# A change to a kernel

A Trainium2 kernel in raw Bass. Each change is traced through the code before it is run; then its result is given, and at the end why.

## The inputs

From the reference program:

~~~python
D_MODEL = 1024
BATCH = 1
SEQ = 512
DEPTH = 2
DEC_BATCH = 8
DEC_SEQ = 8
PAST_LEN = 4096
PAGE_SIZE = 128
N_A_LAYERS = DEPTH // 2
N_B_LAYERS = DEPTH - N_A_LAYERS
SSM_GROUP_WIDTH = 16
SSM_GROUPS = D_MODEL // SSM_GROUP_WIDTH
SSM_STATE = 64
SSM_CHUNK = 128
DT_MIN = 0.001
DT_MAX = 0.1
N_HEADS = 16
HEAD_DIM = 64
N_KV = 4
HEADS_PER_KV = N_HEADS // N_KV
N_BRANCH = 3
CMP_BLOCK = 32
CMP_STRIDE = 16
CMP_HIDDEN = 256
SEL_BLOCK = 64
N_SELECT = 16
WINDOW = 512
Q_BLOCK = 128
ATTN_SCALE = HEAD_DIM ** -0.5
FORCE_SCORE = 1e4
NEG_INF = -1e30
TINY = 1e-30
N_EXPERT_GROUPS = 4
EXPERTS_PER_GROUP = 8
N_EXPERTS = N_EXPERT_GROUPS * EXPERTS_PER_GROUP
TOP_K_IN_GROUP = 2
D_EXPERT = 256
MOE_ROW_BLOCK = 128
DEEPNORM_ALPHA = (2 * DEPTH) ** 0.25
DEEPNORM_BETA = (8 * DEPTH) ** -0.25
LN_EPS = 1e-5
kernel_name = 'yoco_s5_nsa_hmoe_step'
~~~

The reference program's inputs, by name, type and shape:

~~~text
x_prompt: float32 [1, 512, 1024]
x_sample: float32 [8, 8, 1024]
state_ssm: float32 [1, 8, 64, 64, 2]
cache_cmp_kv: float32 [320, 128, 2, 4, 64]
cache_slc_kv: float32 [320, 128, 2, 4, 64]
cache_win_kv: float32 [8, 512, 2, 4, 64]
page_table: int32 [8, 32]
a_w_in: float32 [1, 1024, 1024]
a_lambda_re: float32 [1, 64, 64]
a_lambda_im: float32 [1, 64, 64]
a_log_dt: float32 [1, 64]
a_b_re: float32 [1, 64, 64, 16]
a_b_im: float32 [1, 64, 64, 16]
a_c_re: float32 [1, 64, 16, 64]
a_c_im: float32 [1, 64, 16, 64]
a_d: float32 [1, 1024]
a_w_glu: float32 [1, 1024, 2048]
kv_w: float32 [1024, 1536]
cmp_pe: float32 [2, 32, 64]
cmp_w1: float32 [2, 2048, 256]
cmp_w2: float32 [2, 256, 64]
b_w_qg: float32 [1, 1024, 1072]
b_w_o: float32 [1, 1024, 1024]
moe_w_group: float32 [2, 1024, 4]
moe_w_expert: float32 [2, 1024, 32]
moe_w_gate_up: float32 [2, 32, 1024, 512]
moe_w_down: float32 [2, 32, 256, 1024]
ln_g: float32 [2, 2, 1024]
ln_b: float32 [2, 2, 1024]
~~~

## The kernel

This version passes the check below. Parts that the changes do not touch are left out, as marked.

~~~python
from contextlib import ExitStack
import itertools
import numpy as np
import concourse.bass as bass
from concourse import mybir
F32 = mybir.dt.float32
F32R = mybir.dt.float32r
BF16 = mybir.dt.bfloat16
I32 = mybir.dt.int32
U32 = mybir.dt.uint32
ALU = mybir.AluOpType
ACT = mybir.ActivationFunctionType
AX = mybir.AxisListType.X
P = 128
D = 1024
KT = D // P
SEQ = 512
DEC_B, DEC_S = 8, 8
TOK = SEQ + DEC_B * DEC_S
TILES = [(0, 128), (128, 128), (256, 128), (384, 128), (512, 64)]
NT = len(TILES)
PAST, PAGE = 4096, 128
N_POOL = 320
SG, SP_, SW, CH = 64, 64, 16, 8
NCP = SEQ // CH
NC_ = NCP + DEC_B
NH, HD, NKV, HPK = 16, 64, 4, 4
SCALE = HD ** -0.5
CMP_H = 256
# ... lines 30 to 34 left out
NG, EPG, NE, DE = 4, 8, 32, 256
RB = 64
NMORE = (TOK * 2) // (RB + 1)
NBLK = NE + NMORE
NPAIR = NE // 2
NROW = NBLK * RB
# ... lines 41 to 46 stand in the diff
C3 = float(np.float32(TWO_PI - C1 - C2))
INV_2PI = float(np.float32(1 / TWO_PI))
MAGIC = 12582912.0
def bc(ap, shape):
    return ap.to_broadcast(shape)
class Link:
    def __init__(self, eng, sem, base=0):
        self.eng, self.sem, self.n, self.count = eng, sem, base, 0
    def __call__(self, ins):
        ins.then_inc(self.sem, 1)
        self.n = self.n + 1
        self.count += 1
        self.eng.wait_ge(self.sem, self.n)
class Scope:
# ... lines 61 to 68 left out
    def sb(self, name, shape, dt=F32):
        return self.ctx.enter_context(self.nc.sbuf_tensor(f"{self.name}_{name}", shape, dt))
# ... lines 71 to 73 left out
    def handles(nc, names):
        made = [nc.alloc_semaphore(name=n) for n in names]
        Scope.spent.extend(made)
        return made
    def sem(self, name):
        return Scope.handles(self.nc, [f"{self.name}_{name}"])[0]
def recycle(nc, keep=()):
    with nc.Block() as block:
        @block.gpsimd
        def _(pool):
            nc.clear_and_free_semaphores([x for x in Scope.spent if not any(x is y for y in keep)])
    Scope.spent = list(keep)
def constants(nc, ident, jmat, eps):
    with Scope(nc, "const") as s:
        zeroed, made = s.sem("zeroed"), s.sem("made")
        with nc.Block() as block:
            @block.gpsimd
            def _(pool):
                pool.memset(ident[:, :], 0.0).then_inc(zeroed, 1)
                pool.memset(jmat[:, :], 0.0).then_inc(zeroed, 1)
# ... lines 94 to 106 left out
class Region:
    def __init__(self, arena):
        self.arena = arena
    def __call__(self, off, *shape, dt=F32, np_=P):
        n = int(np.prod(shape))
        if dt is BF16:
            assert n % 2 == 0
            v = self.arena[0:np_, off:off + n // 2].bitcast(BF16)
        else:
            v = self.arena[0:np_, off:off + n]
            if dt is not F32:
                v = v.bitcast(dt)
        if len(shape) == 1:
            return v
        names = "abcdef"[:len(shape)]
        return v.rearrange(f"p ({' '.join(names)}) -> p {' '.join(names)}", **dict(zip(names[1:], shape[1:])))
class Split:
    def __init__(self, n, full, used):
        self.n, self.full, self.used = n, full, used
# ... lines 126 to 130 left out
    def done(self, ins):
        ins.then_inc(self.full, 1)
    def all_used(self, eng, jobs):
        if jobs > 0:
            eng.wait_ge(self.used[0], (jobs + 1) // 2)
        if jobs > 1:
            eng.wait_ge(self.used[1], jobs // 2)
# ... lines 138 to 144 stand in the diff
        rho = R(1280, SG, NCP)
        w_x, et = R(5376, KT, D), R(5376, SG, P)
        gt = R(5376, 8, 2, 8, NCP)
        xT, uc = R(13568, KT, CH, NC_), R(13568, SG, NC_)
        xin = R(18176, 2, D)
        zero, hs, th = R(18176, D), R(19200, DEC_B, SG), R(19712, DEC_B, SG)
# ... lines 151 to 157 left out
        tk = [R(off, CH * NC_) for off in (47560, 37120)]
        yc = [R(off, CH, 8, SW) for off in (18176, 19200, 37696)]
        ho, d, cidx = R(46912, DEC_B + 1, SG), R(47488, KT), R(47496, NCP)
        uT = R(GT_S5, KT, CH * NC_)
        gT = R(GT_S5, KT, NC_, CH)
        at = [24832]
        def place(*shape):
            at[0] += int(np.prod(shape))
# ... lines 166 to 173 stand in the diff
        sn, sh, mag = place(9, 64), place(9, 64), place(9, 64)
        t20 = place(20, 2, 64)
# ... lines 176 to 190 stand in the diff
        GB = 7
        NB = -(-SG // GB)
        Q = 8
        TURN_BACK = 2
# ... lines 195 to 197 left out
        def v_jobs_of(q):
            return -(-(Q * q + Q) // GB)
        def x_rows(i):
# ... lines 201 to 223 stand in the diff
                    sp.wait_ge(used, NTURN + 2 * m + 2)
                    sp.dma_start(u_dram[P * m:P * m + P, :], uT[:, m, :]).then_inc(u_stored, 16)
                sp.wait_ge(u_stored, 16 * KT)
                for st in range(CH):
                    sp.dma_start(uc[SW * st:SW * st + SW, :, :],
                                 u_dram.rearrange("(g w) (s c) -> w s g c", w=SW, s=CH)[:, st]).then_inc(uc_in, 16)
# ... lines 230 to 239 left out
                sp.dma_start(uT, u_dram.rearrange("(k p) t -> p k t", p=P)).then_inc(u_back, 16)
                sp.dma_start(R(5376, 4, 2 * D), w_src[:, 0:4]).then_inc(glu_in[0], 16)
                sp.wait_ge(ho_ready, 1)
                sp.dma_start(R(33024, 2, 2 * D), w_src[:, 4:6]).then_inc(glu_in[1], 16)
                sp.dma_start(x[:, 0:4, :], A["x_prompt"][0].rearrange("(i p) d -> p i d", p=P)).then_inc(x_in, 16)
                sp.dma_start(x[0:64, 4, :], A["x_sample"].rearrange("b t d -> (b t) d")).then_inc(x_in, 16)
                sp.dma_start(h_out, ho).then_inc(h_stored, 16)
                sp.wait_ge(y_full, 8)
                sp.dma_start(R(24832, 2, 2 * D), w_src[:, 6:8]).then_inc(glu_in[2], 16)
                sp.wait_ge(h_stored, 16)
            @block.gpsimd
            def _(pool):
                pool.iota(cidx, pattern=[[1, NCP]], base=0, channel_multiplier=0,
                          allow_small_or_imprecise_dtypes=True).then_inc(cidx_made, 1)
                pool.wait_ge(full, NTURN)
# ... lines 255 to 262 stand in the diff
                    n = TILES[i][1]
                    act.wait_ge(full, job + 1)
                    src = bank[job % 4][:, :].rearrange("p (k t) -> p k t", k=4)[:, :, 0:n].rearrange("p k (c s) -> p k c s", s=CH)
                    dst = xT[:, 4 * h:4 * h + 4, :, 16 * i:16 * i + n // CH].rearrange("p k s c -> p k c s")
# ... lines 267 to 273 stand in the diff
                    nc.scalar.activation(mag[:, k, :], a1, ACT.Exp, scale=float(k)).then_inc(trig, 1)
                for job in range(4):
                    x_turned(job)
                act.wait_ge(ang_ready, 1)
                nc.scalar.activation(sn, ang, ACT.Sin).then_inc(trig, 1)
                nc.scalar.activation(sh, ang, ACT.Sin, scale=0.5).then_inc(trig, 1)
                for job in range(4, NTURN):
                    x_turned(job)
                for job in range(NTURN, NJOB):
                    m, h = (job - NTURN) // 2, (job - NTURN) % 2
                    act.wait_ge(full, job + 1)
# ... lines 285 to 325 left out
            def _(v):
                link = Link(v, dve)
                v.wait_ge(dt_ready, 1)
                v.tensor_scalar(a1, lr, dt[:, 0:1], None, ALU.mult).then_inc(a_ready, 1)
# ... lines 330 to 340 left out
                v.engine_nop().then_inc(ang_ready, 1)
# ... lines 342 to 345 left out
                v.wait_ge(trig, 11)
# ... lines 347 to 383 left out
                for i in range(4):
                    dst = x1 if i < 2 else y1
# ... lines 386 to 389 left out
                for i in range(4):
                    dst = x2 if i < 2 else y2
# ... lines 392 to 597 left out
class Norm:
    def __init__(self, nc, A, R, s, layer, which, ident, x, xT, base, turn_bank, logit_bank, router):
        self.nc, self.A, self.layer, self.which, self.ident, self.x, self.xT = nc, A, layer, which, ident, x, xT
        at = [base]
        def place(*shape):
            n = int(np.prod(shape))
            at[0] += n + n % 2
            return R(at[0] - n - n % 2, *shape)
# ... lines 606 to 662 left out
    def turned(self, act, i):
# ... lines 664 to 681 left out
def glu(nc, A, R, x, ident, w_in, x_in, weights, x_dram):
    with Scope(nc, "glu") as s:
# ... lines 684 to 689 left out
        full, sig, used, fused = (s.sem(n) for n in names)
# ... lines 691 to 695 left out
        with nc.Block() as block:
# ... lines 697 to 748 left out
            def _(pe):
                def turned(k):
# ... lines 751 to 791 left out
DST_OFF = FREE + 96
WT_OFF = FREE + 112
# ... lines 794 to 799 left out
def route(nc, R, name, ident, weights, loaded, lgt_off):
    with Scope(nc, name) as s:
        rt, rt_more = R(RT_OFF, NPAIR, dt=I32), R(RT_MORE_OFF, NMORE, dt=I32, np_=RB)
        be, more = R(BE_OFF, NMORE, dt=I32), R(MORE_OFF, 1, dt=I32)
        dst, wt = R(DST_OFF, NT, 2, dt=I32), R(WT_OFF, 2, NT)
        at = [XT_OFF]
        def place(*shape, dt=F32, np_=P):
            n = int(np.prod(shape))
            n += n % 2
            if at[0] < FREE and at[0] + n > FREE:
                at[0] = MOE_FREE + TOK
            at[0] += n
            return R(at[0] - n, *shape, dt=dt, np_=np_)
# ... lines 813 to 820 left out
        tri, ones = place(P), place(P)
# ... lines 822 to 832 left out
        made, logit, dve, exp_in, exp_out, ohs, ranked, placed, listed = (
            s.sem(n) for n in ("made", "logit", "dve", "exp_in", "exp_out", "ohs", "ranked", "placed", "listed"))
# ... lines 835 to 969 left out
        self.A, self.layer = A, layer
# ... lines 971 to 984 left out
        A, layer = self.A, self.layer
        sp.dma_start(router[:, :, 0:NG], A["moe_w_group"][layer].rearrange("(k p) n -> p k n", p=P)).then_inc(self.router_in, 16)
        sp.dma_start(router[:, :, NG:], A["moe_w_expert"][layer].rearrange("(k p) n -> p k n", p=P)).then_inc(self.router_in, 16)
def experts(nc, R, name, ident, weights, x_dram, y_rows):
    with Scope(nc, name) as s:
        rt = R(RT_OFF, NPAIR, dt=I32)
        at = [XT_OFF]
        def place(*shape, dt=F32):
            n = int(np.prod(shape))
            at[0] += n
            return R(at[0] - n, *shape, dt=dt)
# ... lines 996 to 999 left out
        at[0] = MOE_FREE
        idx = [place(2, dt=I32) for _ in range(2)]
# ... lines 1002 to 1005 left out
        x_in = [s.sem(f"x_in{i}") for i in range(2)]
        y_out = [s.sem(f"y_out{i}") for i in range(2)]
        gather_go, own_wait = s.sem("gather_go"), s.sem("own_wait")
        idx_ready, x_turned, xT_ready, gu_done, sg_ready, h_ready, h_turned, hT_ready, dn_done, y0_ready, y1_ready = (
            s.sem(n) for n in ("idx_ready", "x_turned", "xT_ready", "gu_done", "sg_ready", "h_ready", "h_turned", "hT_ready",
                               "dn_done", "y0_ready", "y1_ready"))
# ... lines 1012 to 1018 left out
        with nc.Block() as block:
# ... lines 1020 to 1088 left out
            def _(v):
                def rows(i, q):
# ... lines 1091 to 1127 left out
def more_experts(nc, A, R, name, layer, ident, weights, x_dram, y_rows):
    with Scope(nc, name) as s:
        rt_more = R(RT_MORE_OFF, NMORE, dt=I32, np_=RB)
        be, more = R(BE_OFF, NMORE, dt=I32), R(MORE_OFF, 1, dt=I32)
        at = [MOE_FREE]
        def place(*shape, dt=F32, np_=RB):
            n = int(np.prod(shape))
            at[0] += n
            return R(at[0] - n, *shape, dt=dt, np_=np_)
        xg, xgT, idx = place(D), place(KT, RB, np_=P), place(2, dt=I32)
# ... lines 1138 to 1140 left out
        w_in, x_in, y_out, gather_go, idx_ready, x_turned, xT_ready, gu_done, sg_ready, h_ready, h_turned, hT_ready, dn_done, y_ready = (
            s.sem(n) for n in ("w_in", "x_in", "y_out", "gather_go", "idx_ready", "x_turned", "xT_ready", "gu_done", "sg_ready",
                               "h_ready", "h_turned", "hT_ready", "dn_done", "y_ready"))
# ... lines 1144 to 1152 left out
        with nc.Block() as block:
# ... lines 1154 to 1209 left out
            def _(v):
                def body(b, first):
# ... lines 1212 to 1224 left out
                    for n in range(2):
                        v.tensor_copy(y[:, 512 * n:512 * n + 512], BY[n][0:RB, :]).then_inc(y_ready, 1)
                if_more(v, None, body)
            @block.scalar
            def _(act):
                def body(b, first):
# ... lines 1231 to 1233 left out
                    nc.scalar.activation(sg, BG[0:RB, 0:DE], ACT.Silu).then_inc(sg_ready, 1)
# ... lines 1235 to 1237 left out
                    nc.scalar.copy(hT.rearrange("p k t -> p (k t)"), BH[:, 0:2 * RB]).then_inc(hT_ready, 1)
                if_more(act, None, body)
def combine(nc, A, R, name, layer, ident, x, y_rows, outs=None, next_in=None):
    with Scope(nc, name) as s:
        dst, wt = R(DST_OFF, NT, 2, dt=I32), R(WT_OFF, 2, NT)
        yg = R(MOE_FREE, NT, 2, D)
        y_in = [s.sem(f"y_in{i}") for i in range(NT)]
        weighed, joined = s.sem("weighed"), s.sem("joined")
# ... lines 1246 to 1248 left out
        with nc.Block() as block:
# ... lines 1250 to 1258 left out
            def _(pool):
                for i, (t0, n) in enumerate(TILES):
                    for k in range(2):
                        pool.indirect_dma_start(out=yg[0:n, i, k, :], out_offset=None, in_=y_rows,
                                                in_offset=bass.IndirectOffsetOnAxis(ap=dst[0:n, i, k:k + 1], axis=0)).then_inc(y_in[i], 16)
# ... lines 1264 to 1297 left out
            @block.tensor
            def _(pe):
                if outs is None:
# ... lines 1301 to 1325 stand in the diff
                 "rows_moved", "diff_made", "x_ready", "mm_done", "mid_moved", "summed", "hid_ready", "out_done", "out_moved", "pe_summed", "pe_chain",
                 "pb", "pb_moved", "zeroed", "w_hi_made", "w_sum_made", "w_split", "w_used", "step_done", "gather_go", "own_wait",
                 "spare_zeroed", "spare_out")
        (pages_in, slc_pages_in, iota_made, rows_made, rows_ready, w2_in, pe_in, idx_ready, turned, hi_moved,
         rows_moved, diff_made, x_ready, mm_done, mid_moved, summed, hid_ready, out_done, out_moved, pe_summed, pe_chain,
         pb, pb_moved, zeroed, w_hi_made, w_sum_made, w_split, w_used, step_done, gather_go, own_wait,
         spare_zeroed, spare_out) = (s.sem(n) for n in names)
        w_in = [s.sem(f"w_in_{n}") for n in ("k", "v")]
        raw_in = [s.sem(f"raw_in{i}") for i in range(4)]
        stored = [s.sem(f"stored{i}") for i in range(2)]
        cache = A["cache_cmp_kv"].rearrange("n (i s) k g d -> (n i) (s k g d)", s=8)
        NU = 2 * DEC_B
        def jobs_of(sp_, first, bias, last):
            kinds = []
            if not (last and sp_ + AHEAD >= 8):
# ... lines 1341 to 1360 left out
        def for_units(eng, unit):
# ... lines 1362 to 1370 left out
            unit(NU - 1, 1, DEC_B - 1, last=True)
        with nc.Block() as block:
            @block.gpsimd
            def _(pool):
                def gather(u, b, first=False):
                    for i in range(4):
# ... lines 1377 to 1383 stand in the diff
                            pool.wait_ge(turned, 16 * u - 8 + 8 * part)
                            pool.sem_inc(gather_go, 1)
                        for h in range(2):
                            i = 2 * part + h
                            pool.indirect_dma_start(out=raw[:, part, h, :], out_offset=None, in_=cache,
                                                    in_offset=bass.IndirectOffsetOnAxis(ap=idx[:, i:i + 1], axis=0)).then_inc(raw_in[i], 16)
                pool.iota(pi[:, :], pattern=[[0, 1]], base=0, channel_multiplier=1).then_inc(iota_made, 1)
# ... lines 1391 to 1397 left out
            def _(sp):
                pt = A["page_table"]
                w1_rows = A["cmp_w1"].rearrange("k (t p) h -> p k t h", p=P)
                with nc.allow_non_contiguous_dma(reason="page numbers, four bytes each"):
                    for g in range(0, 16, 2):
                        src = pt.rearrange("b (h g) -> g (b h)", g=16)[g].partition_broadcast(8)
                        sp.dma_start(raw1[8 * g:8 * g + 8, :], src).then_inc(pages_in, 16)
                    sp.dma_start(w1[:, :, :], w1_rows[:, 0]).then_inc(w_in[0], 16)
# ... lines 1406 to 1416 stand in the diff
                with sp.Fori(0, DEC_B) as b:
                    sp.wait_ge(out_moved, 2 * b + 2 * DEC_B + 2)
                    sp.dma_start(cv_dram[bass.ds(b, 1)].rearrange("o p n -> p (o n)"), made[:, :, :].rearrange("p a n -> p (a n)")).then_inc(stored[1], 16)
# ... lines 1420 to 1423 left out
            def _(pe):
# ... lines 1425 to 1427 left out
                def turn(before, b2, kv, of_unit, st):
# ... lines 1429 to 1431 left out
                    if before is not None:
# ... lines 1433 to 1438 left out
                    ins.then_inc(turned, 1)
# ... lines 1440 to 1464 left out
                def unit(u, kv, b, first=False, bias=False, swap=False, fresh=False, last=False):
                    parity = parity_of(u)
                    for sp_ in range(8):
                        if (first or fresh) and sp_ % 2 == 0:
                            pe.wait_ge(w_split, 4 * kv + sp_ // 2 + 1)
                        kinds = jobs_of(sp_, first, bias, last)
                        def job(i):
                            kind, gp = kinds[i]
                            b2 = bank_of(parity, sp_, i, first, bias, last)
                            before = job_before(u, sp_, i, first, bias, last)
# ... lines 1475 to 1482 left out
                        r, at = sp_ % NR, 0
                        for n, (var, m) in enumerate(itertools.product(range(3), range(2))):
                            if m == 0 and var < 2:
                                pe.wait_ge(x_ready, 16 * u + 2 * sp_ + 1 + var)
                            if sp_ == 0 and not first:
                                if var == 0:
                                    pe.wait_ge(mid_moved, 2 * u - 1 + m)
# ... lines 1490 to 1496 stand in the diff
                            elif swap and n == 5 and sp_ % 2 == 1:
                                ins.then_inc(step_done, 1)
                            if n in (0, 1, 2) and at < len(kinds) and (n != 1 or len(kinds) == 3):
# ... lines 1500 to 1507 left out
            def steps_of(sp_, last):
                nxt = sp_ + AHEAD
                return (None if last and nxt >= 8 else nxt), (None if last and nxt > 8 else nxt - 1)
            @block.scalar
            def _(act):
                def move_rows(b2, t, k, e):
                    act.wait_ge(turned, t + 1)
                    if not (isinstance(t, int) and t < 4):
                        act.wait_ge(x_ready, t - 2 - e)
                    for g2 in range(2):
                        src = BT[b2][64 * g2:64 * g2 + 64, :].rearrange("p (q n two) -> p two q n", q=2, two=2)
                        dst = rows[k % 2][64 * e:64 * e + 64].rearrange("p v (q g) n -> p v q g n", g=2)[:, 0:2, :, g2, :]
                        ins = nc.scalar.copy(dst, src)
                    ins.then_inc(rows_moved, 1)
                def odd_hi(n, k):
                    act.wait_ge(rows_moved, 2 * n + 2)
                    nc.scalar.copy(hi[:, k % NR, 0], rows[k % 2][:, 1]).then_inc(hi_moved, 1)
                def diff_hi(n, k):
                    act.wait_ge(diff_made, n + 1)
                    nc.scalar.copy(hi[:, k % NR, 1:3], rows[k % 2][:, 2:4]).then_inc(hi_moved, 1)
                def move_mid(u):
# ... lines 1529 to 1532 left out
                    for m in range(2):
                        act.wait_ge(mm_done, 6 * u + 1 + m)
                        nc.scalar.copy(hid[m][:, :, 0:256:2], BM[m][:, :].rearrange("p (g n) -> p g n", g=NKV)).then_inc(mid_moved, 1)
                def weights_hi(kv, quarter):
                    ts = slice(2 * quarter, 2 * quarter + 2)
                    if quarter == 0:
                        act.wait_ge(w_in[kv], 16)
                    if kv == 1:
                        act.wait_ge(step_done, quarter + 1) if quarter < 3 else act.wait_ge(mm_done, 6 * DEC_B)
                    for var, half in ((2, 0), (1, 8)):
                        nc.scalar.copy(w_hi[:, var, ts], w1[:, half + 2 * quarter:half + 2 * quarter + 2]).then_inc(w_hi_made, 1)
                    act.wait_ge(w_sum_made, 4 * kv + quarter + 1)
                    nc.scalar.copy(w_hi[:, 0, ts], w_sum[:, :, :]).then_inc(w_hi_made, 1)
                def activate(u, kv, gp, m):
# ... lines 1547 to 1549 left out
                    part = hid[m][:, 2 * gp:2 * gp + 2, :]
                    nc.scalar.activation(part, part, ACT.Gelu_apprx_tanh, bias=pe_bias[:, 2 * kv + m:2 * kv + m + 1]).then_inc(hid_ready, 1)
                def unit(u, kv, b, first=False, bias=False, swap=False, fresh=False, last=False):
                    parity = parity_of(u)
                    for sp_ in range(8):
                        kinds = jobs_of(sp_, first, bias, last)
                        nxt, split = steps_of(sp_, last)
                        places = {e: bank_of(parity, sp_, i, first, bias, last) for i, (kind, e) in enumerate(kinds) if kind == "turn"}
                        if nxt is not None:
# ... lines 1559 to 1564 stand in the diff
                            move_rows(places[1], turn_at(u, sp_, 1), nxt, 1)
                            odd_hi(8 * u + nxt, nxt)
                        if sp_ == 0 and not first:
                            for gp in range(2):
# ... lines 1569 to 1577 left out
                with nc.allow_non_contiguous_dma(reason="page numbers, four bytes each"):
                    for g in range(1, 16, 2):
                        src = pt.rearrange("b (h g) -> g (b h)", g=16)[g].partition_broadcast(8)
                        act.dma_start(raw1[8 * g:8 * g + 8, :], src).then_inc(pages_in, 16)
                act.dma_start(w2[:, :, :, :], A["cmp_w2"].rearrange("k (m p) d -> p k m d", p=P)).then_inc(w2_in, 16)
                act.dma_start(peT[:, :, :], A["cmp_pe"]).then_inc(pe_in, 16)
# ... lines 1584 to 1595 left out
            def _(v):
                def differ(n, k):
                    r = rows[k % 2]
                    v.wait_ge(rows_moved, 2 * n + 2)
# ... lines 1600 to 1609 stand in the diff
                        v.wait_ge(stored[kv], 16 * b)
                    if isinstance(b, int) and b == 0 and kv == 1 and gp == 0:
                        v.wait_ge(stored[0], 16 * DEC_B)
                        v.memset(made[96:P, 1, :], 0.0).then_inc(zeroed, 1)
# ... lines 1614 to 1621 left out
                def add(u, half, m):
# ... lines 1623 to 1627 left out
                    v.tensor_tensor(hid[m][:, :, half:256:2], BM[n + m][:, :].rearrange("p (g n) -> p g n", g=NKV),
                                    hid[m][:, :, 0:256:2], ALU.add).then_inc(summed, 1)
                def weights_lo(kv, quarter):
                    ts, n = slice(2 * quarter, 2 * quarter + 2), 4 * kv + quarter
                    if quarter == 0:
                        v.wait_ge(w_in[kv], 16)
                    if n > 0:
                        v.wait_ge(w_split, n)
                    w0, w1_ = w1[:, 2 * quarter:2 * quarter + 2], w1[:, 8 + 2 * quarter:10 + 2 * quarter]
                    v.tensor_tensor(w_sum[:, :, :], w0, w1_, ALU.add).then_inc(w_sum_made, 1)
# ... lines 1638 to 1644 left out
                    v.tensor_tensor(w_lo[:, 0, ts], w_sum[:, :, :], w_hi[:, 0, ts], ALU.subtract).then_inc(w_split, 1)
                chain = Link(v, pe_chain)
                def weigh(kv, part):
                    if part == 0:
                        v.wait_ge(pe_in, 16)
                        v.wait_ge(w_in[kv], 16)
# ... lines 1651 to 1660 left out
                    if part == 1:
                        v.sem_inc(pe_summed, 1)
                        if kv == 0:
                            v.sem_inc(w_used, 1)
                def unit(u, kv, b, first=False, bias=False, swap=False, fresh=False, last=False):
                    parity = parity_of(u)
                    for sp_ in range(8):
# ... lines 1668 to 1679 left out
                        for i, (kind, gp) in enumerate(kinds):
# ... lines 1681 to 1683 left out
                            elif kind == "bias":
                                k = 0 if first else 1
                                v.wait_ge(pb, k + 1)
                                v.tensor_copy(pe_bias[:, 2 * k:2 * k + 2], BT[b2][:, 0:2]).then_inc(pb_moved, 1)
# ... lines 1688 to 1726 left out
A_FREE = GT_OFF + NT * 48 + 16
# ... lines 1728 to 1732 left out
def projections(nc, A, R, outs, gate_dram, first_in):
    with Scope(nc, "proj") as s:
# ... lines 1735 to 1740 left out
        wq_in, full, stored, gates_done = (s.sem(n) for n in ("wq_in", "full", "stored", "gates_done"))
# ... lines 1742 to 1826 left out
def compress_prompt(nc, A, R, ident, pe_bias, rows, ckp, cvp):
    with Scope(nc, "cp") as s:
        NS = 32
        raw = R(A_FREE, 2 * HR, np_=NS)
        xt = R(A_FREE + 2 * HR, 2, 8, NKV, NS)
        w1 = R(A_FREE + 2 * HR + 2048, 2, 16, CMP_H)
        w2 = R(A_FREE + 2 * 2 * HR + 2048, 2, 2, HD)
        hid = R(A_FREE + 2 * 2 * HR + 2304, 2, 2, NKV, NS)
        bank = s.banks()
        raw_in, w_in, turned, moved_a, moved_v, mm_done, hid_ready, out_done, dve = (
# ... lines 1837 to 1897 left out
def attention_masks(nc, R, cm, cma, cm01, nmask, wmask, hsum, forced):
    with Scope(nc, "masks") as s:
        ones, qi, qf = R(A_FREE, P), R(A_FREE + P, P, dt=I32), R(A_FREE + 2 * P, P)
        pi, l_i, cid = (R(A_FREE + 3 * P + 2 * n, 1, dt=I32) for n in range(3))
        lf, gl = R(A_FREE + 3 * P + 6, 1), R(A_FREE + 3 * P + 8, 1)
        li8, nm8 = R(A_FREE + 3 * P + 10, 8), R(A_FREE + 3 * P + 18, 8)
        made, dve = s.sem("made"), s.sem("dve")
# ... lines 1905 to 1940 left out
def prompt_attention(nc, A, R, ident, ckp, cvp, cm, cma, cm01, kt_s, oT):
    with Scope(nc, "pa") as s:
        kv, q = R(KV_OFF, NT, 3, 512), R(Q_OFF, 8, TOK)
        gates = R(GT_OFF, NT, 16, 3)
        at = [A_FREE]
        def place(*shape, np_=P):
            n = int(np.prod(shape))
            at[0] += n + n % 2
            return R(at[0] - n - n % 2, *shape, np_=np_)
# ... lines 1950 to 1958 left out
        psS = [s.ctx.enter_context(nc.psum_tensor(f"pa_s{i}", [P, 2, 512], F32)) for i in range(2)]
        psT = [s.ctx.enter_context(nc.psum_tensor(f"pa_t{i}", [P, 512], F32)) for i in range(2)]
# ... lines 1961 to 2154 left out
def sample_queries(nc, R, gate_dram, gs):
    with Scope(nc, "sq") as s:
        q, qbd = R(Q_OFF, 8, TOK), R(QBD_OFF, DEC_B, 2, P)
        zeroed, done, g_in = s.sem("zeroed"), s.sem("done"), s.sem("g_in")
        with nc.Block() as block:
# ... lines 2160 to 2163 left out
            def _(v):
                v.wait_ge(zeroed, 1)
                for g in range(NKV):
                    gp, g2 = g // 2, g % 2
                    r = slice(64 * g2, 64 * g2 + 64)
                    dst = qbd[r, :, gp, 32 * g:32 * g + 32].rearrange("p b (n l) -> p b n l", n=HPK)
# ... lines 2170 to 2180 left out
def sample_attention(nc, A, R, ident, idx_slc, ck_dram, cv_dram, kt_s, nmask, wmask, hsum, forced, gs, oT, wo_in):
    with Scope(nc, "sa") as s:
        qbd, kv4 = R(QBD_OFF, DEC_B, 2, P), R(KV4_OFF, 3, 512)
        at = [S_FREE]
        def place(*shape, dt=F32):
            n = int(np.prod(shape))
            w = n // 2 if dt is BF16 else n
            w += w % 2
            at[0] += w
            return R(at[0] - w, *shape, dt=dt)
        NS, NB, NPIECE, RAW = 10, 9, 12, 7
        raw = [place(4, 512) for _ in range(RAW)]
# ... lines 2193 to 2209 left out
        psK, psS, psT, C, O = bank[0:2], bank[2:4], bank[4], bank[5], bank[6:8]
# ... lines 2211 to 2601 left out
def attention_out(nc, A, R, x, ident, oT, w_in, weights, x_dram):
    with Scope(nc, "ao") as s:
# ... lines 2604 to 2606 left out
        full, used = s.sem("full"), s.sem("used")
# ... lines 2608 to 2610 left out
        with nc.Block() as block:
# ... lines 2612 to 2620 left out
            def _(pe):
                def product(j):
                    t0, h = TILES[j // 2][0], j % 2
                    if j == 0:
                        pe.wait_ge(w_in, 32)
# ... lines 2626 to 2629 left out
                    ins.then_inc(full, 1)
                def last_product():
# ... lines 2632 to 2637 left out
                    ins.then_inc(full, 1)
# ... lines 2639 to 2652 left out
            def _(act):
                for i in range(NT):
                    if i == 4:
                        act.wait_ge(full, 9)
# ... lines 2657 to 2664 left out
            def _(v):
                link = Link(v, norm.dve)
                for j in range(10):
                    i, h = j // 2, j % 2
                    n = TILES[i][1]
                    v.wait_ge(full, min(j, 8) + 1)
# ... lines 2671 to 2680 left out
OUTS = {"y_prompt": [1, SEQ, D], "y_sample": [DEC_B, DEC_S, D], "h_last": [P, DEC_B + 1, SG],
        "p_cmp": [1, SEQ, 2, NKV, HD], "p_slc": [1, SEQ, 2, NKV, HD], "p_win": [1, SEQ, 2, NKV, HD],
        "s_cmp": [DEC_B, DEC_S, 2, NKV, HD], "s_slc": [DEC_B, DEC_S, 2, NKV, HD], "s_win": [DEC_B, SEQ, 2, NKV, HD]}
def build(nc, A, O):
    def dram(name, shape, dt=F32):
        return nc.dram_tensor(name, shape, dt).ap()
    Scope.spent = []
    with Scope(nc, "all") as s:
        ident, jmat = s.sb("ident", [P, P]), s.sb("jmat", [P, P])
        A["eps"] = s.sb("eps", [P, 1])
        idx_cmp, idx_slc = s.sb("idx_cmp", [P, 4 * DEC_B], I32), s.sb("idx_slc", [P, 8 * DEC_B], I32)
        pe_bias, gates_s = s.sb("pe_bias", [P, 4]), s.sb("gates_s", [P, DEC_B, 3])
# ... lines 2693 to 2705 stand in the diff
            weights = Weights(nc, A, R, layer)
            if layer == 0:
                glu(nc, A, R, x, ident, glu_in, x_in, weights, x_dram)
            else:
                attention(nc, A, O, R, x, ident, idx_slc, pe_bias, gates_s, ck_dram, cv_dram, dram("gates", [DEC_B * DEC_S, NH * 3]), kv_in,
                          weights, x_dram)
            recycle(nc, weights.signals)
            route(nc, R, f"route{layer}", ident, weights, 2 * layer, (LGT_OFF, 43200)[layer])
            experts(nc, R, f"moe{layer}", ident, weights, x_dram, y_rows)
            more_experts(nc, A, R, f"more{layer}", layer, ident, weights, x_dram, y_rows)
            recycle(nc)
            kv_in = Scope.handles(nc, [f"kv_weights{layer}_in"])[0]
            combine(nc, A, R, f"comb{layer}", layer, ident, x, y_rows, next_in=first_kv_weights(A, R, kv_in) if layer == 0 else None,
                    outs=(O["y_prompt"], O["y_sample"]) if layer == 1 else None)
def attention(nc, A, O, R, x, ident, idx_slc, pe_bias, gates_s, ck_dram, cv_dram, gate_dram, kv_in, weights, x_dram):
    at = [XT_OFF]
    def place(*shape):
        at[0] += int(np.prod(shape))
        return R(at[0] - int(np.prod(shape)), *shape)
    projections(nc, A, R, [O[n] for n in ("p_cmp", "p_slc", "p_win", "s_cmp", "s_slc", "s_win")], gate_dram, kv_in)
# ... lines 2726 to 2737 left out
def kernel(**inputs):
# ... lines 2739 to 2751 left out
    arrays, A, O = {}, {}, {}
# ... lines 2753 to 2755 left out
        A[n] = nc.dram_tensor(f"in_{n}", a.shape, _mybir.dt.from_np(a.dtype), kind="ExternalInput").ap()
    for n, shape in OUTS.items():
        O[n] = nc.dram_tensor(f"out_{n}", shape, _mybir.dt.float32, kind="ExternalOutput").ap()
# ... lines 2759 to 2766 left out
~~~

## The check

Each version is built for the chip and then run in the instruction-level simulator with its race detector on. The run must end, and the outputs must be finite and agree with the reference within bounds. A version can fail by a data race, a semaphore race, a deadlock, NaN or inf, wrong values, a read of memory that it has not written, or a refusal by the build. The simulator fills memory that was never written with NaN and refuses most reads of bytes that still belong to an earlier tile. The race detector takes semaphore waits and drains, with what follows from them, as order. Queue order serves between TensorE's matmuls and transposes, except in the row-tile case below; on another engine it does not order a compute instruction's write after an earlier compute instruction's read, whatever the distance. It also counts as data races, when nothing orders them, two engines on one PSUM bank and 32-partition quadrant, reads included; two matmuls from different row tiles of one tiling mode into one bank and quadrant; and two Pool instructions in which different Q7 cores both read or both write the same 16 partitions, the cores being counted from each operand's start partition. A wait on an engine's compute instruction covers its earlier compute instructions. Most reads of SBUF or PSUM bytes last written under another tensor's name are refused, padding included.

## Change 1, to the kernel above

~~~diff
--- before.py
+++ after.py
@@ -41,6 +41,7 @@
 ALPHA = (2 * 2) ** 0.25
 EPS = 1e-5
 ARENA = 52800
+ARENA_AT = 18112
 TWO_PI = 2 * np.pi
 C1 = 6.28125
 C2 = float(np.float32(np.round((TWO_PI - C1) * 2 ** 22) / 2 ** 22))
@@ -138,7 +139,20 @@
 def glu_weights(R):
     at = (5376, 7424, 9472, 11520, 33024, 35072, 24832, 26880)
     return [R(o, 2 * D) for o in at]
-def s5(nc, A, R, ident, jmat, x, u_dram, h_out, glu_in, x_in):
+def s5_inputs(A, R, xt_in, wx_in, par_in):
+    xin, w_x = R(18176, 2, D), R(5376, KT, D)
+    lr, li, ldt = (R(24832 + o, n, np_=64) for o, n in ((0, 64), (64, 64), (128, 1)))
+    b_in, c_in = R(24962, 2, 1024, np_=64), R(27010, 16, 2, 64, np_=64)
+    params = [(lr, A["a_lambda_re"][0]), (li, A["a_lambda_im"][0]),
+              (ldt, A["a_log_dt"].rearrange("o g -> g o")),
+              (b_in[:, 0, :], A["a_b_re"][0].rearrange("g p w -> g (p w)")),
+              (b_in[:, 1, :], A["a_b_im"][0].rearrange("g p w -> g (p w)")),
+              (c_in[:, :, 0, :], A["a_c_re"][0]),
+              (c_in[:, :, 1, :], A["a_c_im"][0])]
+    return ([(dst, src, par_in) for dst, src in params],
+            [(xin[:, i, :], A["x_prompt"][0, 128 * i:128 * i + 128, :], xt_in[i]) for i in range(2)] +
+            [(w_x, A["a_w_in"][0].rearrange("(k p) n -> p k n", p=P), wx_in)])
+def s5(nc, A, R, ident, jmat, x, u_dram, h_out, glu_in, x_in, xt_in, wx_in, par_in):
     with Scope(nc, "s5") as s:
         tab = R(0, 20, 64)
         x1, x2, y1, y2 = (R(off, SG, SW) for off in (1280, 2304, 3328, 4352))
@@ -166,8 +180,8 @@
             return R(at[0] - int(np.prod(shape)), *shape, np_=64)
         lr, li = place(64), place(64)
         ldt, dt = place(1), place(1)
-        b_in, bb = place(2, 1024), place(2, 1024)
-        c_in = place(16, 2, 64)
+        b_in, c_in = place(2, 1024), place(16, 2, 64)
+        bb = place(2, 1024)
         tmp = place(1024)
         a1, th0 = place(64), place(64)
         rnd, ang = place(9, 64), place(9, 64)
@@ -176,15 +190,14 @@
         den, rden, nr, t1, t2, zr, zi = (place(64) for _ in range(7))
         assert at[0] <= 38720
         bank = s.banks()
-        names = ("par_in", "wx_in", "d_in", "dt_ready", "a_ready", "ang_ready", "trig", "dve", "t20_ready", "bb_ready", "turned", "moved", "jdone",
+        names = ("d_in", "dt_ready", "a_ready", "ang_ready", "trig", "dve", "t20_ready", "bb_ready", "turned", "moved", "jdone",
                  "full", "used", "u_stored", "e_ready", "k_full", "k_moved", "et_full", "et_moved", "cidx_made", "zeroed", "angles", "sins",
                  "o_ready", "rho_made", "uc_in", "hs_in", "tt_in", "v_full", "v_moved", "j_full", "j_used", "gs_ready", "hp_ready", "ho_ready",
                  "h_stored", "u_back", "y_full", "y_moved", "yT_full", "yT_used", "skipped", "g_ready", "scanned")
-        (par_in, wx_in, d_in, dt_ready, a_ready, ang_ready, trig, dve, t20_ready, bb_ready, turned, moved, jdone,
+        (d_in, dt_ready, a_ready, ang_ready, trig, dve, t20_ready, bb_ready, turned, moved, jdone,
          full, used, u_stored, e_ready, k_full, k_moved, et_full, et_moved, cidx_made, zeroed, angles, sins,
          o_ready, rho_made, uc_in, hs_in, tt_in, v_full, v_moved, j_full, j_used, gs_ready, hp_ready, ho_ready,
          h_stored, u_back, y_full, y_moved, yT_full, yT_used, skipped, g_ready, scanned) = (s.sem(n) for n in names)
-        xt_in = [s.sem(f"xt_in{i}") for i in range(2)]
         NTURN = 2 * NT
         NJOB = NTURN + 2 * KT
         half = CH * NC_ // 2
@@ -201,23 +214,14 @@
             if i < 4:
                 return A["x_prompt"][0, 128 * i:128 * i + 128, :]
             return A["x_sample"].rearrange("b t d -> (b t) d")
-        LOADS = [(lr, A["a_lambda_re"][0]), (li, A["a_lambda_im"][0]),
-                 (ldt, A["a_log_dt"].rearrange("o g -> g o")),
-                 (b_in[:, 0, :], A["a_b_re"][0].rearrange("g p w -> g (p w)")),
-                 (b_in[:, 1, :], A["a_b_im"][0].rearrange("g p w -> g (p w)")),
-                 (c_in[:, :, 0, :], A["a_c_re"][0]),
-                 (c_in[:, :, 1, :], A["a_c_im"][0])]
         def coef(row):
             return bc(tab[:, row, :].unsqueeze(2), [P, SG, SW])
         with nc.Block() as block:
             @block.sync
             def _(sp):
-                for i in range(NT):
-                    if i >= 2:
-                        sp.wait_ge(full, 2 * (i - 1))
+                for i in range(2, NT):
+                    sp.wait_ge(full, 2 * (i - 1))
                     sp.dma_start(xin[0:TILES[i][1], i % 2, :], x_rows(i)).then_inc(xt_in[i % 2], 16)
-                    if i == 1:
-                        sp.dma_start(w_x, A["a_w_in"][0].rearrange("(k p) n -> p k n", p=P)).then_inc(wx_in, 16)
                 sp.wait_ge(full, NTURN)
                 sp.dma_start(hs, A["state_ssm"]).then_inc(hs_in, 16)
                 for m in range(KT):
@@ -255,8 +259,6 @@
                 pool.memset(zero, 0.0).then_inc(zeroed, 1)
             @block.scalar
             def _(act):
-                for dst, src in LOADS:
-                    act.dma_start(dst, src).then_inc(par_in, 16)
                 act.dma_start(d, A["a_d"]).then_inc(d_in, 16)
                 def x_turned(job):
                     i, h = job // 2, job % 2
@@ -267,7 +269,7 @@
                     for k in range(4):
                         ins = nc.scalar.copy(dst[:, k], src[:, k])
                     ins.then_inc(used, 1)
-                act.wait_ge(par_in, 16 * len(LOADS))
+                act.wait_ge(par_in, 16 * 7)
                 nc.scalar.activation(dt, ldt, ACT.Exp).then_inc(dt_ready, 1)
                 act.wait_ge(a_ready, 1)
                 for k in range(9):
@@ -1301,25 +1303,28 @@
                     for i in range(NT):
                         norm.turn(pe, i)
 HR = 4096
-def compress_cache(nc, A, ident, idx_cmp, idx_slc, pe_bias, ck_dram, cv_dram, spare_rows):
+def compress_cache(nc, A, R, ident, idx_cmp, idx_slc, pe_bias, ck_dram, cv_dram, spare_rows, s5_in):
     with Scope(nc, "cc") as s:
-        raw = Region(s.sb("raw", [P, 4 * HR]))(0, 2, 2, HR)
-        w1 = s.sb("w1", [P, 16, CMP_H])
-        ones = s.sb("ones", [P, 1])
-        raw1, raw2 = s.sb("raw1", [P, 16], I32), s.sb("raw2", [P, 64], I32)
-        pi, p8, p32 = s.sb("pi", [P, 1], I32), s.sb("p8", [P, 1], I32), s.sb("p32", [P, 1], I32)
-        f8, f32_, part_ = s.sb("f8", [P, 1]), s.sb("f32", [P, 1]), s.sb("part", [P, 2])
-        w_hi, w_lo, w_sum = s.sb("w_hi", [P, 3, 8, CMP_H], F32R), s.sb("w_lo", [P, 3, 8, CMP_H], F32R), s.sb("w_sum", [P, 2, CMP_H])
-        pe_sum = w_sum[:, 0]
+        def at(name, off, *shape, dt=F32):
+            return nc.alloc_sbuf_tensor_at(f"cc_{name}", [P, *shape], dt, offset=ARENA_AT + 4 * off)
         NR = 4
         AHEAD = NR - 1
-        hi, lo = s.sb("hi", [P, NR, 3, NKV, P], F32R), s.sb("lo", [P, NR, 3, NKV, P], F32R)
-        rows = [s.sb(f"rows{i}", [P, 4, NKV, P]) for i in range(2)]
-        hid = [s.sb(f"hid{m}", [P, NKV, 256]) for m in range(2)]
-        w2 = s.sb("w2", [P, 2, 2, HD])
-        peT = s.sb("peT", [P, 2, 16])
-        made = s.sb("made", [P, 2, 256])
-        idx = s.sb("idx", [P, 4], I32)
+        lo_a, lo_b = at("lo_a", 0, 2, 3, NKV, P, dt=F32R), at("lo_b", 21760, 2, 3, NKV, P, dt=F32R)
+        lo = [(lo_a, lo_b)[i // 2][:, i % 2] for i in range(NR)]
+        hid = [at(f"hid{m}", 3072 + 1024 * m, NKV, 256) for m in range(2)]
+        w2 = at("w2", 5120, 2, 2, HD)
+        raw = at("raw", 5376, 2, 2, HR)
+        w1, w_sum = at("w1", 24832, 16, CMP_H), at("w_sum", 28928, 2, CMP_H)
+        pe_sum = w_sum[:, 0]
+        w_hi, w_lo = at("w_hi", 29440, 3, 8, CMP_H, dt=F32R), at("w_lo", 35584, 3, 8, CMP_H, dt=F32R)
+        hi = at("hi", 41728, NR, 3, NKV, P, dt=F32R)
+        rows = [at(f"rows{i}", 47872 + 2048 * i, 4, NKV, P) for i in range(2)]
+        made, peT = at("made", 51968, 2, 256), at("peT", 52480, 2, 16)
+        raw1, raw2, idx = at("raw1", 52512, 16, dt=I32), at("raw2", 52528, 64, dt=I32), at("idx", 52592, 8, dt=I32)
+        pi, p8, p32 = (at(n, 52600 + 8 * i, 1, dt=I32) for i, n in enumerate(("pi", "p8", "p32")))
+        f8, f32_, ones = (at(n, 52624 + 8 * i, 1) for i, n in enumerate(("f8", "f32", "ones")))
+        part_ = at("part", 52648, 2)
+        params_in, inputs_in = s5_inputs(A, R, *s5_in)
         bank = s.banks()
         BT, BM = bank[0:2], bank[2:8]
         names = ("pages_in", "slc_pages_in", "iota_made", "rows_made", "rows_ready", "w2_in", "pe_in", "idx_ready", "turned", "hi_moved",
@@ -1377,7 +1382,7 @@
                         if not first:
                             pool.wait_ge(raw_in[i], 16 * u)
                     col = idx_cmp[:, 0:4] if first else idx_cmp[:, bass.ds(4 * b, 4)]
-                    pool.tensor_copy(idx[:, :], col).then_inc(idx_ready, 1)
+                    pool.tensor_copy(idx[:, 0:4], col).then_inc(idx_ready, 1)
                     pool.wait_ge(idx_ready, u + 1)
                     for part in range(2):
                         if not first:
@@ -1406,11 +1411,11 @@
                     for g in range(4):
                         src = pt.rearrange("b (j g) -> g (b j)", g=4)[g].partition_broadcast(32)
                         sp.dma_start(raw2[32 * g:32 * g + 32, :], src).then_inc(slc_pages_in, 16)
-                sp.wait_ge(w_used, 1)
-                sp.dma_start(w1[:, :, :], w1_rows[:, 1]).then_inc(w_in[1], 16)
                 sp.wait_ge(spare_zeroed, 1)
                 sp.wait_ge(raw_in[3], 16)
                 sp.dma_start(spare_rows.rearrange("(b r) n -> r b n", r=RB), bc(hid[0][0:RB, :, :].rearrange("p a n -> p (a n)").unsqueeze(1), [RB, NMORE, D])).then_inc(spare_out, 16)
+                sp.wait_ge(w_used, 1)
+                sp.dma_start(w1[:, :, :], w1_rows[:, 1]).then_inc(w_in[1], 16)
                 with sp.Fori(0, DEC_B) as b:
                     sp.wait_ge(out_moved, 2 * b + 2)
                     sp.dma_start(ck_dram[bass.ds(b, 1)].rearrange("o p n -> p (o n)"), made[:, :, :].rearrange("p a n -> p (a n)")).then_inc(stored[0], 16)
@@ -1490,7 +1495,7 @@
                                 else:
                                     pe.wait_ge(summed, 4 * u - 5 + 2 * var + m)
                             for i, (w, x) in enumerate(((w_hi, hi), (w_hi, lo), (w_lo, hi))):
-                                ins = pe.matmul(BM[n][:, :], w[:, var, sp_, P * m:P * m + P], x[:, r, var, :, :],
+                                ins = pe.matmul(BM[n][:, :], w[:, var, sp_, P * m:P * m + P], (lo[r] if x is lo else x[:, r])[:, var, :, :],
                                                 start=(sp_ == 0 and i == 0), stop=(sp_ == 7 and i == 2))
                             if sp_ == 7:
                                 ins.then_inc(mm_done, 1)
@@ -1559,6 +1564,12 @@
                             move_rows(places[0], turn_at(u, sp_, 0), nxt, 0)
                         if split is not None:
                             diff_hi(8 * u + split, split)
+                        if last and sp_ == 0:
+                            for dst, src, sem in params_in:
+                                act.dma_start(dst, src).then_inc(sem, 16)
+                        if last and sp_ == 5:
+                            for dst, src, sem in inputs_in:
+                                act.dma_start(dst, src).then_inc(sem, 16)
                         if sp_ == 7:
                             move_mid(u)
                         if nxt is not None:
@@ -1600,10 +1611,10 @@
                     v.tensor_tensor(r[:, 2, :, 0:127], r[:, 0, :, 1:128], r[:, 1, :, 0:127], ALU.subtract)
                     v.tensor_tensor(r[:, 3], r[:, 0], r[:, 1], ALU.subtract).then_inc(diff_made, 1)
                     v.wait_ge(hi_moved, 2 * n + 1)
-                    v.tensor_tensor(lo[:, k % NR, 0], r[:, 1], hi[:, k % NR, 0], ALU.subtract).then_inc(x_ready, 1)
+                    v.tensor_tensor(lo[k % NR][:, 0], r[:, 1], hi[:, k % NR, 0], ALU.subtract).then_inc(x_ready, 1)
                 def diff_lo(n, k):
                     v.wait_ge(hi_moved, 2 * n + 2)
-                    v.tensor_tensor(lo[:, k % NR, 1:3], rows[k % 2][:, 2:4], hi[:, k % NR, 1:3], ALU.subtract).then_inc(x_ready, 1)
+                    v.tensor_tensor(lo[k % NR][:, 1:3], rows[k % 2][:, 2:4], hi[:, k % NR, 1:3], ALU.subtract).then_inc(x_ready, 1)
                 def out(b2, kv, of_unit, gp, b):
                     v.wait_ge(out_done, 2 * of_unit + gp + 1)
                     if gp == 0 and not (isinstance(b, int) and b == 0):
@@ -2693,13 +2704,15 @@
         ck_dram, cv_dram = dram("ck", [DEC_B, P, 512]), dram("cv", [DEC_B, P, 512])
         y_rows = dram("y_rows", [NROW, D])
         constants(nc, ident, jmat, A["eps"])
-        compress_cache(nc, A, ident, idx_cmp, idx_slc, pe_bias, ck_dram, cv_dram, y_rows[NE * RB:NROW])
-        recycle(nc)
-        R = Region(s.sb("arena", [P, ARENA]))
+        s5_in = Scope.handles(nc, ["s5_x0_in", "s5_x1_in", "s5_weights_in", "s5_params_in"])
+        s5_in = (s5_in[0:2], s5_in[2], s5_in[3])
+        R = Region(nc.alloc_sbuf_tensor_at("arena", [P, ARENA], F32, offset=ARENA_AT))
+        compress_cache(nc, A, R, ident, idx_cmp, idx_slc, pe_bias, ck_dram, cv_dram, y_rows[NE * RB:NROW], s5_in)
+        recycle(nc, [*s5_in[0], *s5_in[1:]])
         x = R(X_OFF, NT, D)
         glu_in = Scope.handles(nc, [f"glu_weights{i}_in" for i in range(3)])
         x_in = Scope.handles(nc, ["glu_x_in"])[0]
-        s5(nc, A, R, ident, jmat, x, dram("u", [D, TOK]), O["h_last"], glu_in, x_in)
+        s5(nc, A, R, ident, jmat, x, dram("u", [D, TOK]), O["h_last"], glu_in, x_in, *s5_in)
         recycle(nc, [*glu_in, x_in])
         for layer in range(2):
             x_dram = dram(f"x{layer}", [TOK, D])
~~~

### Trace

1. The hunks, in order.
- `ARENA_AT = 18112`: byte offset of the arena.
- `s5_inputs`: builds destination and source lists under the name `arena`. `xin` is at word 18176 (2048 words), `w_x` at 5376 (8192), `lr, li, ldt` at 24832, 24896, 24960, `b_in` at 24962, `c_in` at 27010.
- `s5`: `place` order becomes `b_in, c_in, bb`; `par_in`, `wx_in`, `xt_in` come from outside.
- `s5` Sync: the first two `xin` loads and the `w_x` load go; the loop starts at i = 2. Scalar: the `LOADS` loop goes, the wait is `16 * 7`.
- `compress_cache`: every buffer becomes a `cc_` tensor at a fixed offset over the arena; `lo` splits into `lo_a`, `lo_b`; `raw` is no longer a Region view; `idx` has 8 columns.
- `idx[:, 0:4]` copy; the spare-rows DMA moves ahead of the `w_used` wait; the matmul and Vector lines use `lo[r]`.
- Scalar `unit`: `params_in` DMAs at `last and sp_ == 0`, `inputs_in` DMAs at `last and sp_ == 5`.
- `build`: four semaphores are made early and kept by `recycle`; the arena is placed at `ARENA_AT`.

2. Space. The arena ends at 18112 + 4·52800 = 229312 bytes; a partition has 224 KiB = 229376, so 64 bytes remain. Below it lie, among other things, 16384 bytes of scratch, then `ident` 512, `jmat` 512, `eps` 4, `idx_cmp` 128, `idx_slc` 256, `pe_bias` 16, `gates_s` 96: 1524 bytes, 1580 with each rounded to 32. 16384 + 1580 = 17964, under 18112. The last `cc_` tensor ends at word 52650, inside 52800.

3. Layout in words: `lo_a` 0–3072, `hid` 3072–5120, `w2` 5120–5376, `raw` 5376–21760, `lo_b` 21760–24832, `w1` 24832–28928, `w_sum` –29440, `w_hi` –35584, `w_lo` –41728, `hi` –47872, `rows` –51968, `made` –52480, `peT` –52512, `raw1` –52528, `raw2` –52592, then the small ones in steps of 8. They are disjoint. All offsets are multiples of 4 bytes, so element alignment holds.

4. Do the addresses of `s5_inputs` match `place` in `s5`? `lr` 24832, `li` 24896, `ldt` 24960, `dt` 24961, `b_in` 24962–27010, `c_in` 27010–29058, `bb` after. They match, and both sides use the name `arena`, so the reads in `s5` find bytes written under their own name. Seven parameter DMAs give 112 = `16 * 7`. `xt_in[0]`, `xt_in[1]`, `wx_in` each get the same first 16, and all four survive `recycle`.

5. `lo[r]`: `(lo_a, lo_b)[i // 2][:, i % 2]` has shape [P, 3, NKV, P], and `[:, var, :, :]` gives the same [P, 4, 128] operand in F32R. `k % NR` indexes a Python list; `nxt` and `split` come from `sp_ + AHEAD`, which are Python integers. `x is lo` picks the list correctly.

6. The parameter DMAs cover words 24832–29058 on partitions 0–63. That is all of `w1` and the first 130 words of `w_sum`, hence also `pe_sum = w_sum[:, 0]`. They issue on Scalar at `sp_ == 0` of unit 15. Who last read these bytes? Scalar's `weights_hi(1, ·)`, Vector's `weights_lo(1, ·)` and `weigh(1, ·)`, and the bias job that raises `pb`. `weights_hi(1, ·)` and `weights_lo(1, ·)` belong to the swap to kv = 1, around units 7 and 8; `weigh(1, ·)` and the bias job come earlier, in unit 1. TensorE waits `pe.wait_ge(w_split, 4 * kv + sp_ // 2 + 1)` in the fresh unit, up to 8, and `w_split` rides on Vector's last read of `w_sum` after `w_hi` was made. Scalar has since waited on `turned` and `mm_done` of later units, and on `x_ready` from later Vector instructions, which cover earlier ones. The Sync write of `w1` is covered by `w_in[1]`. The chain closes.

7. The input DMAs land in `raw`. With `HR = 4096`, `raw[:, part, h]` starts at 5376 + 8192·part + 4096·h. `w_x` (5376–13568) is exactly part 0. `xin` (18176–20224) lies inside part 1, h = 1 (17664–21760), on all 128 partitions. So both parts are overwritten at `sp_ == 5` of the last unit.

8. Who reads `raw` last? The TensorE turns, 16 per unit. The gather waits `pool.wait_ge(turned, 16 * u - 8 + 8 * part)`: for u = 1, part 0 needs 8 and part 1 needs 16. So turns 1–8 of a unit read part 0 and turns 9–16 read part 1. For unit 15 part 0 is free at `turned` = 248 and part 1 at 256.

9. What has Scalar waited for at the new point? `steps_of(sp_, True)` gives `nxt = sp_ + 3`, None from 8 on. Each `nxt` has two `move_rows`, e = 0 and e = 1, each with `act.wait_ge(turned, t + 1)`. At `sp_ == 4`, `nxt = 7`, the last step of the unit. From `act.wait_ge(rows_moved, 2 * n + 2)` with n = 8u + nxt, turn t is 2n + e, so 2·127 + 1 = 255 and the wait is `turned >= 256`. That happens in the second half of `sp_ == 4`, before `sp_ == 5` begins. At `sp_ == 5`, `nxt` is None and `split = 7`. `jobs_of` agrees: `not (last and sp_ + AHEAD >= 8)` guards the turns. `turn_at` is left out; the printed counts put every read of `raw` before the DMAs issue. The gather writes into `raw` were waited for by those turns, through `raw_in`, in left-out lines.

10. Is the wait truly ahead of the DMA? It is a wait instruction on the Scalar queue, and the Trainium skill ("DMA: Bandwidth & Descriptors") states that semaphore waits for a DMA are taken on the issuing sequencer before dispatch. The preceding Scalar instructions, `diff_hi` and `move_rows`, touch `hi`, `rows` and PSUM, none of the DMA targets. No same-queue write-after-read arises at `sp_ == 5`. At `sp_ == 0`, Scalar's own reads of `w1` and `w_sum` are covered by way of `w_hi_made`, Vector and `w_split` as in step 6.

11. Are the DMAs placed inside a hardware loop? `unit(NU - 1, 1, DEC_B - 1, last=True)` is the final call of `for_units`, traced once, so each semaphore is raised once per DMA.

12. The reordered Sync lines. The spare DMA reads `hid[0]` after `spare_zeroed` and `raw_in[3] >= 16`; neither depends on `w_in[1]`. It now issues earlier, so whoever waits on `spare_out` is released sooner. Before, `spare_out` followed `w_used`; the `w1` load still waits on `w_used` itself. `raw_in[3]` is waited at 16, while a second increment comes only with the gather of unit 1. Earlier the wait stood behind `w_used`; now it is reached early, and the next gather into that slot waits for `raw_in[i] >= 16 * u` on Pool first, so 16 is made by the first DMA alone. No cycle appears.

13. DMAs in flight across the block end. `xin`, `w_x` and the parameters are waited for in `s5` on the kept semaphores. Other `s5` writes into bytes once named `cc_` come after the block boundary. Does `s5` read arena bytes it never wrote? The arena was earlier allocated after `compress_cache` freed its tensors, so such a read was already over another name's bytes; the only moved items are `bb` and `c_in`, and `bb` is written before `bb_ready`. `dt` at 24961 is written by the Exp activation. Removed with the Sync block was no wait: `i >= 2` waits remain, `full >= 2` for i = 2, 4 for i = 3, 6 for i = 4.

14. `idx[:, 0:4]` is written and `idx[:, i:i + 1]`, i < 4, is read; columns 4–7 are never read.

15. Weighing. No fault follows from the printed lines. The riskiest new access is the `xin` DMA over `raw` part 1 in the last unit; it is closed by `act.wait_ge(turned, t + 1)` reaching 256 at `sp_ == 4`. Next is the parameter load over `w1` and `w_sum`, closed through `w_split`. Remaining risk sits in left-out lines: `turn_at`, the late readers of `w1`, and the handling of overlapping named tensors. The forecast is a pass.

Verdict before the run: it passes the check (chance of passing: 66 in 100).

### Result

The version passed the check. It also gave the right result on a Trainium2 chip.

## Why change 1 passed

A near version read memory that it had not written, or went out of bounds:

~~~text
RuntimeError: Attempt to read data for sbuf tensor all_arena (id: 36) accessed memory that's potentially conflicting with
  - cc_w1 (line 70, 
~~~

From that version to this one (the hunks that bear on the fault; one other is left out):

~~~diff
--- before.py
+++ after.py
@@ -42,4 +42,5 @@
 EPS = 1e-5
 ARENA = 52800
+ARENA_AT = 18112
 TWO_PI = 2 * np.pi
 C1 = 6.28125
@@ -1303,26 +1304,26 @@
                         norm.turn(pe, i)
 HR = 4096
-def compress_cache(nc, A, ident, idx_cmp, idx_slc, pe_bias, ck_dram, cv_dram, spare_rows, s5_in):
+def compress_cache(nc, A, R, ident, idx_cmp, idx_slc, pe_bias, ck_dram, cv_dram, spare_rows, s5_in):
     with Scope(nc, "cc") as s:
+        def at(name, off, *shape, dt=F32):
+            return nc.alloc_sbuf_tensor_at(f"cc_{name}", [P, *shape], dt, offset=ARENA_AT + 4 * off)
         NR = 4
         AHEAD = NR - 1
-        step = [P, NR // 2, 3, NKV, P]
-        lo_a, hid_ = s.sb("lo_a", step, F32R), s.sb("hid", [P, 2, NKV, 256])
-        w2 = s.sb("w2", [P, 2, 2, HD])
-        raw_ = Region(s.sb("raw", [P, 4 * HR]))
-        lo_b, w1_ = s.sb("lo_b", step, F32R), Region(s.sb("w1", [P, 18 * CMP_H]))
-        raw, w1, w_sum = raw_(0, 2, 2, HR), w1_(0, 16, CMP_H), w1_(16 * CMP_H, 2, CMP_H)
+        lo_a, lo_b = at("lo_a", 0, 2, 3, NKV, P, dt=F32R), at("lo_b", 21760, 2, 3, NKV, P, dt=F32R)
+        lo = [(lo_a, lo_b)[i // 2][:, i % 2] for i in range(NR)]
+        hid = [at(f"hid{m}", 3072 + 1024 * m, NKV, 256) for m in range(2)]
+        w2 = at("w2", 5120, 2, 2, HD)
+        raw = at("raw", 5376, 2, 2, HR)
+        w1, w_sum = at("w1", 24832, 16, CMP_H), at("w_sum", 28928, 2, CMP_H)
         pe_sum = w_sum[:, 0]
-        w_hi, w_lo = s.sb("w_hi", [P, 3, 8, CMP_H], F32R), s.sb("w_lo", [P, 3, 8, CMP_H], F32R)
-        hi = s.sb("hi", [P, NR, 3, NKV, P], F32R)
-        rows = [s.sb(f"rows{i}", [P, 4, NKV, P]) for i in range(2)]
-        lo = [(lo_a, lo_b)[i // 2][:, i % 2] for i in range(NR)]
-        hid = [hid_[:, m] for m in range(2)]
-        made, peT = s.sb("made", [P, 2, 256]), s.sb("peT", [P, 2, 16])
-        raw1, raw2, idx = s.sb("raw1", [P, 16], I32), s.sb("raw2", [P, 64], I32), s.sb("idx", [P, 4], I32)
-        pi, p8, p32 = s.sb("pi", [P, 1], I32), s.sb("p8", [P, 1], I32), s.sb("p32", [P, 1], I32)
-        f8, f32_, ones, part_ = s.sb("f8", [P, 1]), s.sb("f32", [P, 1]), s.sb("ones", [P, 1]), s.sb("part", [P, 2])
-        params_in, inputs_in = s5_inputs(A, lambda off, *shape, np_=P: (raw_(off - 5376, *shape, np_=np_) if off < 21760 else
-                                                                         w1_(off - 24832, *shape, np_=np_)), *s5_in)
+        w_hi, w_lo = at("w_hi", 29440, 3, 8, CMP_H, dt=F32R), at("w_lo", 35584, 3, 8, CMP_H, dt=F32R)
+        hi = at("hi", 41728, NR, 3, NKV, P, dt=F32R)
+        rows = [at(f"rows{i}", 47872 + 2048 * i, 4, NKV, P) for i in range(2)]
+        made, peT = at("made", 51968, 2, 256), at("peT", 52480, 2, 16)
+        raw1, raw2, idx = at("raw1", 52512, 16, dt=I32), at("raw2", 52528, 64, dt=I32), at("idx", 52592, 8, dt=I32)
+        pi, p8, p32 = (at(n, 52600 + 8 * i, 1, dt=I32) for i, n in enumerate(("pi", "p8", "p32")))
+        f8, f32_, ones = (at(n, 52624 + 8 * i, 1) for i, n in enumerate(("f8", "f32", "ones")))
+        part_ = at("part", 52648, 2)
+        params_in, inputs_in = s5_inputs(A, R, *s5_in)
         bank = s.banks()
         BT, BM = bank[0:2], bank[2:8]
@@ -2706,7 +2707,7 @@
         s5_in = Scope.handles(nc, ["s5_x0_in", "s5_x1_in", "s5_weights_in", "s5_params_in"])
         s5_in = (s5_in[0:2], s5_in[2], s5_in[3])
-        compress_cache(nc, A, ident, idx_cmp, idx_slc, pe_bias, ck_dram, cv_dram, y_rows[NE * RB:NROW], s5_in)
+        R = Region(nc.alloc_sbuf_tensor_at("arena", [P, ARENA], F32, offset=ARENA_AT))
+        compress_cache(nc, A, R, ident, idx_cmp, idx_slc, pe_bias, ck_dram, cv_dram, y_rows[NE * RB:NROW], s5_in)
         recycle(nc, [*s5_in[0], *s5_in[1:]])
-        R = Region(s.sb("arena", [P, ARENA]))
         x = R(X_OFF, NT, D)
         glu_in = Scope.handles(nc, [f"glu_weights{i}_in" for i in range(3)])
~~~

The place most likely to break was the name under which the early `s5` loads are written. `s5` reads `lr`, `ldt`, `b_in`, `c_in`, `xin` and `w_x` through `R`, the arena tensor. The deciding rule comes from the check and its message: most reads of bytes last written under another tensor's name are refused.

The near version passed `s5_inputs` a lambda over `raw_` and `w1_`, so the DMAs wrote under the names of those `cc_` tensors, and it made the arena only after `compress_cache`. The message names this pair: a read of `all_arena` "potentially conflicting with" `cc_w1`. The read is likely of the parameters from word 24832, which `w1_(off - 24832, ...)` placed in `w1`.

This version makes `R = Region(nc.alloc_sbuf_tensor_at("arena", ...))` before `compress_cache` and calls `s5_inputs(A, R, *s5_in)`, so writer and reader share one name. The `at(...)` offsets, all based on `ARENA_AT`, fix which `cc_` tensors the loads overwrite: `w1` and `w_sum` from 24832, `raw` from 5376. That overwrite needs order too: Scalar issues `inputs_in` at `sp_ == 5`, after `act.wait_ge(turned, t + 1)` for the last step. No chip run of the near version is shown; the message shows a naming refusal only.

The trace in hindsight. Step 4 decided it: both sides use the name `arena`. The last step ranked ordering risks above this.

One number in step 2 is false: with `eps` and `pe_bias` rounded up to 32 bytes each, the 1524 bytes become 1568, not 1580, so the sum is 17952, not 17964. It still lies under 18112. Step 12 holds: Pool's wait for `raw_in[i] >= 16 * u` keeps the second gather from issuing before the first has landed, so 16 does come from the first DMA alone.

Step 9 rested on the left-out `turn_at` and the partly printed `jobs_of`; step 13 on left-out `bb` writes. The pass settles these doubts, as far as order and reads go, and that overlapping named tensors build.

To carry over. When loads for a later phase are issued early into memory that the current phase still holds, check that the DMA destination carries the same tensor name that the later phase reads, and that the issuing queue has waited for the last reader of the bytes overwritten.
